# A change to a kernel

A Trainium2 kernel in raw Bass. Each change is traced through the code before it is run; then its result is given, and at the end why.

## The inputs

From the reference program:

~~~python
D_MODEL = 1024
BATCH = 1
SEQ = 256
DEPTH = 2
N_EVEN = (DEPTH + 1) // 2
N_ODD = DEPTH // 2
A_QK_DIM = 64
A_V_DIM = 2 * A_QK_DIM
A_WIDTH = D_MODEL // 2
A_HEADS = A_WIDTH // A_V_DIM
ROPE_DIM = A_QK_DIM // 4
ROPE_THETA = 500000.0
Q_BLOCK = 128
B_WIDTH = D_MODEL // 2
B_HEADS = 8
B_HEAD_DIM = B_WIDTH // B_HEADS
CONV_WIDTH = 4
LRU_C = 8.0
IN_WIDTH = 3 * A_WIDTH + 2 * B_WIDTH
POOL_WINDOWS = (2, 4, 8, 16)
POOL_GROUPS = len(POOL_WINDOWS)
POOL_GROUP_DIM = D_MODEL // POOL_GROUPS
FFN_DIM = 2816
N_EXPERTS = 8
TOP_K = 2
EXPERT_DIM = 3584
NORM_EPS = 1e-6
SUBLN_EPS = 1e-5
DEPTH_2 = 1
GRID_W = 64
CTX_LEN = 256
CHUNK = 64
F_TINY = 1e-30
DN_HEADS = 4
DN_DK = 128
DN_DV = 128
DN_QK = DN_HEADS * DN_DK
DN_V = DN_HEADS * DN_DV
CONV_K = 3
HG_HEADS = 4
HG_DK = 128
HG_DV = 128
HG_K = HG_HEADS * HG_DK
HG_V = HG_HEADS * HG_DV
N_GROUPS = 4
EXPERTS_PER_GROUP = 8
N_EXPERTS_2 = N_GROUPS * EXPERTS_PER_GROUP
TOP_K_IN_GROUP = 2
D_EXPERT = D_MODEL // 2
MOE_BLOCK = 128
def setup_inputs(seed=0):
    out = dict(first_inputs(seed))
    for name, value in second_inputs(seed + 1).items():
        if name != "x":
            out[name + "_2"] = value
    return out
def setup_inputs(seed=0):
    import zlib
    import numpy as np
    out = dict(_drawn_inputs(seed))
    spreads = {}
    factors = {'rg_ba': 8.0,
     'rg_bx': 8.0,
     'ctx_2': 4.888,
     'c_ctx_2': 8.0,
     'b_ada_2': 3.017,
     'g_mix_2': 8.0,
     'g_ffn_2': 5.401,
     'g_final_2': 7.408,
     'dn_norm_g_2': 8.0,
     'hg_norm_g_2': 8.0,
     'b_router_grp_2': 8.0,
     'b_router_exp_2': 35.772}
    for name, (base, spread) in spreads.items():
        noise = np.random.default_rng([zlib.crc32(name.encode()), seed]).standard_normal(out[name].shape)
        drawn = base * np.exp(spread * noise) if base else spread * noise
        out[name] = jnp.asarray(drawn.astype(out[name].dtype))
    for name, factor in factors.items():
        out[name] = (out[name] * factor).astype(out[name].dtype)
    return out
~~~

## The kernel

This version passes the check below. Parts that the changes do not touch are left out, as marked.

~~~python
import math
from contextlib import ExitStack
import numpy as np
import concourse.bass as bass
from concourse import mybir
F32 = mybir.dt.float32
ALU = mybir.AluOpType
ACT = mybir.ActivationFunctionType
AX = mybir.AxisListType
P = 128
D = 1024
KC = D // P
S = 256
NT = S // P
H = 4
# ... lines 16 to 22 left out
NSLOT = 6
SLOT = 4096
LEVELS = (1, 2, 4, 8, 16, 32, 64)
BIG = 1.0e30
LN_TINY = 1e-30
C_ID, C_ONE, C_LE, C_GE, C_IOTA = 0, 128, 256, 384, 512
# ... lines 29 to 37 left out
    at, out = 0, {}
# ... lines 39 to 105 left out
    s_, t_ = np.arange(S)[:, None], np.arange(S)[None, :]
# ... lines 107 to 110 left out
def build(nc, ins, out):
    ctx = ExitStack()
    with ctx:
# ... lines 114 to 128 left out
        def inc(name):
            if name not in shared:
                return sem(name)
            k = emitted[name] = emitted.get(name, 0) + 1
            group, value = place[name, k]
            emitted[group] = emitted.get(group, 0) + 1
            assert emitted[group] == value, (name, k)
            return sem(group)
        def at(name, value):
            if name not in shared:
                return sem(name), value
            group, total = place[name, value]
            return sem(group), total
        def sb(name, shape):
            return ctx.enter_context(nc.sbuf_tensor(name, shape, F32))
        ring = sb("ring", [P, NSLOT, SLOT])
# ... lines 145 to 154 left out
        arena = sb("arena", [P, NAR])
        ps = ctx.enter_context(nc.psum_tensor("ps", [P, 8, 512], F32))
        def area(off, *dims):
            n = int(np.prod(dims))
            assert off + n <= NAR, (off, dims)
            v = arena[:, off:off + n]
            if len(dims) == 2:
                return v.rearrange("p (a b) -> p a b", a=dims[0])
            if len(dims) == 3:
                return v.rearrange("p (a b c) -> p a b c", a=dims[0], b=dims[1])
            if len(dims) == 4:
                return v.rearrange("p (a b c d) -> p a b c d", a=dims[0], b=dims[1], c=dims[2])
            return v
        taken = [0]
        def sm(*dims):
            n = int(np.prod(dims))
            o = taken[0]
            taken[0] += n
            assert taken[0] <= 640
            v = small[:, o:o + n]
            if len(dims) == 2:
                v = v.rearrange("p (a b) -> p a b", a=dims[0])
            if len(dims) == 3:
                v = v.rearrange("p (a b c) -> p a b c", a=dims[0], b=dims[1])
            return v
        flat = ps[:, :, :].rearrange("p b n -> p (b n)")
        def bank(b, *dims):
            v = ps[:, b, :]
            if len(dims) == 2:
                v = ps[:, b, 0:dims[0] * dims[1]].rearrange("p (a b) -> p a b", a=dims[0])
            return v
        ident = table[:, C_ID:C_ID + P]
        ones = table[:, C_ONE:C_ONE + P]
        tri_le = table[:, C_LE:C_LE + P]
        tri_ge = table[:, C_GE:C_GE + P]
        iota = table[:, C_IOTA:C_IOTA + P]
        def level_mask(n, transposed):
            o = C_LVL + 256 * n + (P if transposed else 0)
            return table[:, o:o + P]
# ... lines 194 to 199 left out
        def over(ap, n):
            shape = list(ap.shape)
            return ap[..., None].to_broadcast(shape + [n])
        def rep(ap, m):
            return ap[:, None, :].to_broadcast([P, m, ap.shape[-1]])
# ... lines 205 to 250 left out
        ss, ms, lnv, rstd = sm(NT), sm(NT), sm(NT), sm(NT)
        lamv = area(16924, 4, 64)
        lams = sm(8)
        mx, smx, rsm = sm(8), sm(8), sm(8)
        o4, o4b, o4c = sm(4), sm(4), sm(4)
        nl, nl2, nl3 = sm(4), sm(4), sm(4)
        mx1, mx2, dm, e2_, g1_, g2_ = sm(NT), sm(NT), sm(NT), sm(NT), sm(NT), sm(NT)
        i1_ = sm(NT)
# ... lines 259 to 265 left out
        cmax, rnd, rndt = sm(1), sm(1), sm(1)
        rounds_i = [ctx.enter_context(nc.sbuf_tensor("rounds%d" % i, [P, 1], mybir.dt.int32)) for i in range(2)]
        mod = sm(48, 2)
        scT = [v[:, :].rearrange("p (k c) -> p k c", c=32) for v in (rowsA, rowsB)]
        gA, gC, gM = sm(KC), sm(KC), sm(KC)
# ... lines 271 to 278 stand in the diff
        cres = facc
        fgrow = area(15360, D)
        kF = area(0, 4, 512)
        kTok = area(2048, 4, H, P)
        vTok = area(4096, 4, H, P)
        qF = area(6144, 4, S)
        oF = area(7168, 4, S)
        xraw = area(8192, 4, 2, S + 2)
        kc = area(10256, 4, 512)
# ... lines 288 to 294 stand in the diff
        hq = area(0, 4, S)
        hv = area(1024, 4, 512)
        og = area(3072, 4, S)
# ... lines 298 to 350 left out
        while len(plan) % NSLOT:
            plan.append(("pad%d" % len(plan), None, 0, 0, ("down_done", 1)))
        M1 = len(plan)
        U1 = F1 // UW
        UNITS = E1 * U1
# ... lines 356 to 362 stand in the diff
        plan2 += [("brd", *rows("w_br_dn_2", 0, 4), ("br", 4)), ("brh", *rows("w_br_hg_2", 0, 4), ("br", 8))]
        plan2 += [("wo%d" % i, *cols("w_out_2", 512 * i), ("y2_ready", i + 1)) for i in range(2)]
        while len(plan2) % NSLOT:
            plan2.append(("padb%d" % len(plan2), None, 0, 0, ("y2_ready", 1)))
        P2 = M1 + 3 * UNITS
        M2 = P2 + len(plan2)
        number.update({e[0]: P2 + i for i, e in enumerate(plan2)})
        PAIRS = E2 // 2
# ... lines 371 to 382 stand in the diff
            return ring[:, i % NSLOT, 0:k * n].rearrange("p (k n) -> p k n", k=k)
        block = ctx.enter_context(nc.Block())
        @block.sync
        def _(sp):
            def load(i, before):
                _, src, k, n, _ = entry(i)
# ... lines 389 to 394 left out
            def stream_units(x, R, first):
                def fetch(t, e, w, j):
# ... lines 397 to 399 left out
                    sp.dma_start(ring[:, s_, :].rearrange("p (k n) -> p k n", k=k), src.rearrange("(k p) n -> p k n", p=P))\
# ... lines 401 to 488 left out
        def _(pe):
            mm = nc.tensor.matmul
            def take(name):
                i = number[name]
                _, src, k, n, _ = entry(i)
                pe.wait_ge(*at("loaded%d" % (i % NSLOT), 16 * (i // NSLOT + 1)))
                return slot(i, k, n)
            def chain(outp, pairs):
                n = len(pairs)
                for i, (l, r) in enumerate(pairs):
                    last = mm(outp, l, r, start=(i == 0), stop=(i == n - 1))
                return last
# ... lines 501 to 535 left out
            def units_round(x, R):
# ... lines 537 to 561 left out
                def expert(e, b, n0, h0):
# ... lines 563 to 575 left out
                    def turn(j):
                        pe.wait_ge(*at("m1_act", n0 + j + 1))
                        for r in range(3):
                            last = nc.tensor.transpose(ps[:, 2, r * P:(r + 1) * P], un_act[:, r, :], ident)
                        last.then_inc(inc("m1_T"), 1)
# ... lines 581 to 668 left out
            def routed_pairs():
# ... lines 670 to 673 left out
                chain(ps[:, 7, 2 * E:3 * E], [(ones, seli[:, 0, 0:E]), (ones, seli[:, 1, 0:E])]).then_inc(inc("rank2_sum"), 1)
# ... lines 675 to 681 left out
            def routed_units():
# ... lines 683 to 686 left out
                chain(ps[:, 7, 2 * E:3 * E], [(ones, seli[:, 0, 0:E]), (ones, seli[:, 1, 0:E])]).then_inc(inc("rank1_sum"), 1)
# ... lines 688 to 697 left out
            nc.tensor.transpose(ps[:, 7, 128:128 + NB], rowsB[0:NB, :], ident[0:NB, 0:NB]).then_inc(inc("colsT_ready"), 1)
# ... lines 699 to 829 left out
            for m in range(4):
                chain(ps[:, 4 + m, 0:S], [(w[:, k, m * P:(m + 1) * P], hTx[:, k, :]) for k in range(KC)])\
                    .then_inc(inc("k_proj"), 1)
            w = take("v")
            for m in range(4):
                chain(ps[:, m, :], [(w[:, k, m * P:(m + 1) * P], hT[:, k, :]) for k in range(KC)])\
                    .then_inc(inc("v2_proj"), 1)
# ... lines 837 to 841 left out
            last.then_inc(inc("q_proj"), 1)
# ... lines 843 to 852 left out
            for t in range(4):
                mm(ps[:, 7, t * 8:t * 8 + 4], tri_le, gdec[:, t, 0:4], start=True, stop=True)
                last = mm(ps[:, 7, t * 8 + 4:t * 8 + 8], tri_ge, gdec[:, t, 4:8], start=True, stop=True)
            last.then_inc(inc("gcs_sum"), 1)
            pe.wait_ge(*at("kF_ready", 1))
            for t in range(4):
                for h in range(H):
                    last = nc.tensor.transpose(ps[:, t, h * P:(h + 1) * P], kF[:, h, t * P:(t + 1) * P], ident)
# ... lines 861 to 865 left out
            for t in range(4):
                for h in range(H):
                    last = nc.tensor.transpose(ps[:, 4 + t, h * P:(h + 1) * P], vc[:, h, t * P:(t + 1) * P], ident)
            last.then_inc(inc("vT_ready"), 1)
            pe.wait_ge(*at("kTok_ready", 1))
            pe.wait_ge(*at("q_sq", 1))
            for i in range(2):
                last = mm(ps[:, i, :], ones, sq[:, 2 * i:2 * i + 2, 0:S], start=True, stop=True)
# ... lines 874 to 956 stand in the diff
                last = chain(ps[:, m // 2, (m % 2) * S:(m % 2 + 1) * S],
                             [(w[:, k, m * P:(m + 1) * P], hTx[:, k, :]) for k in range(KC)])
            last.then_inc(inc("zd_proj"), 1)
            pe.wait_ge(*at("o_sq", 1))
            for i in range(2):
                last = mm(ps[:, 2 + i, :], ones, rs[:, 2 * i:2 * i + 2, :], start=True, stop=True)
            last.then_inc(inc("o_ss"), 1)
            w = take("hq")
            for m in range(4):
                last = chain(ps[:, 4 + m // 2, (m % 2) * S:(m % 2 + 1) * S],
                             [(w[:, k, m * P:(m + 1) * P], hTx[:, k, :]) for k in range(KC)])
            last.then_inc(inc("hq_proj"), 1)
            for d in range(2):
# ... lines 970 to 974 left out
                for m in range(4):
                    last = chain(ps[:, 4 + m, :], [(w[:, k, m * P:(m + 1) * P], hT[:, k, :]) for k in range(KC)])
# ... lines 977 to 1035 left out
                for t in range(NT):
                    for h in range(H):
                        pairs = [(hv[:, t, h * P:(h + 1) * P], attT[:, t, h, :]), (Sg[:, h, :], qe[:, h, t * P:(t + 1) * P])]
# ... lines 1039 to 1090 left out
        def _(ve):
            V = nc.vector
            def done(ins_, name="ve_step"):
                count[name] = count.get(name, 0) + 1
                ins_.then_inc(inc(name), 1)
                ve.wait_ge(*at(name, count[name]))
# ... lines 1097 to 1417 left out
            for m in range(4):
                ve.wait_ge(*at("k_proj", m + 1))
# ... lines 1420 to 1422 left out
            for m in range(4):
                ve.wait_ge(*at("v2_proj", m + 1))
# ... lines 1425 to 1427 left out
            ve.wait_ge(*at("q_proj", 1))
# ... lines 1429 to 1434 left out
            done(V.tensor_tensor(gdec, ba[:, :, 8:16], rep(dtb, 4), ALU.add), "g_pre")
            ve.wait_ge(*at("sp_ln", 1))
            done(V.tensor_scalar(gdec, gdec, 0.0, None, ALU.max))
            done(V.tensor_tensor(gdec, gdec, spa, ALU.add))
            done(V.scalar_tensor_tensor(gdec, gdec, -1.0, rep(alog, 4), ALU.mult, ALU.mult), "gdec_ready")
            ve.wait_ge(*at("gcs_sum", 1))
            done(V.tensor_copy(gcs, ps[:, 7, 0:32].rearrange("p (t n) -> p t n", t=4)), "gcs_ready")
            ve.wait_ge(*at("egc_ready", 1))
            done(V.tensor_tensor(bg, beta, egc, ALU.mult), "bg_ready")
            ve.wait_ge(*at("k_rs", 1))
            done(V.tensor_tensor(kF, kc, sq, ALU.mult), "kF_ready")
            ve.wait_ge(*at("vT_ready", 1))
            for t in range(4):
                last = V.tensor_copy(vTok[:, t, :, :], bank(4 + t, 4, P))
# ... lines 1449 to 1512 stand in the diff
                ve.wait_ge(*at("z_silu", i + 1))
                done(V.tensor_tensor(dst, src_of(rs), src_of(zs), ALU.mult), "y_gated")
            gated(0, oF, colB("dn_norm_g_2"), oF, lambda v: v)
            done(V.tensor_tensor(lbl, colB("hg_lb_logits_2", 0, 4), colB("hg_lb_logits_2", 0, 4), ALU.subtract), "lb_shift")
# ... lines 1517 to 1519 left out
            done(V.tensor_tensor(lb, lbw, lbw, ALU.subtract))
            done(V.tensor_scalar(omlb, lb, -1.0, 1.0, ALU.mult, ALU.add))
            for d in range(2):
# ... lines 1523 to 1532 left out
                step = 1 if d == 0 else -1
                for h in range(H):
                    for q_ in range(2):
                        o_ = (ggx, ggc)[q_][:, h, ::step]
# ... lines 1537 to 1577 left out
                for t in range(NT):
                    o_ = og[:, :, t * P:(t + 1) * P]
# ... lines 1580 to 1650 left out
        def _(ac):
            def act(*a, **k):
                return nc.scalar.activation(*a, **k)
            def done(ins_, name="ac_step"):
                count[name] = count.get(name, 0) + 1
                ins_.then_inc(inc(name), 1)
                ac.wait_ge(*at(name, count[name]))
            def norm(i, src=res, need=None):
                name, value = need or ("res_ready", i)
                ac.wait_ge(*at(name, value))
# ... lines 1661 to 1666 left out
            def route(i):
                ac.wait_ge(*at("top%d_diff" % i, 1))
                done(act(e2_, dm, ACT.Exp), "top%d_exp" % i)
                ac.wait_ge(*at("rounds%d_ready" % i, 1))
            def units_round(x, R):
                G_ = E1 + 1
                def turned(g, b):
                    ac.wait_ge(*at("m1_gath", R * G_ + g + 1))
                    act(un_GcT[:, b, 0:4, :].rearrange("p i q -> p (i q)"), ps[:, 7, :], ACT.Copy)
                    ac.wait_ge(*at("m1_xg", R * G_ + g + 1))
                    act(un_GcT[:, b, 4:6, :], ps[:, 5:7, 4 * C1:512], ACT.Copy).then_inc(inc("m1_gcT"), 1)
                gate = flat[:, 0:3 * S].rearrange("p (r m n) -> p r m n", r=3, m=2)[:, :, 0, :]
                turned(0, 0)
                with ac.Fori(0, E1 // 2) as p:
                    for b in range(2):
# ... lines 1682 to 1691 left out
                        act(ysb[:, 0:3 * S], flat[:, 3 * 512:3 * 512 + 3 * S], ACT.Copy).then_inc(inc("m1_y"), 1)
# ... lines 1693 to 1698 left out
            def pairs_round(x, R):
                G_ = PAIRS + 1
                def turned(g, b):
                    ac.wait_ge(*at("m2_gath", R * G_ + g + 1))
                    act(GcT[:, b, :, :], ps[:, 7, 0:NT * P].rearrange("p (t q) -> p t q", t=NT), ACT.Copy).then_inc(inc("m2_gcT"), 1)
                turned(0, 0)
                with ac.Fori(0, PAIRS // 2) as q:
                    for b in range(2):
# ... lines 1707 to 1711 left out
                        act(pr_actT, ps[:, 0, :].rearrange("p (c q) -> p c q", c=4), ACT.Copy).then_inc(inc("m2_aT"), 1)
                        turned(p + 1, 1 - b)
                        ac.wait_ge(*at("m2_dn", n))
                        act(ysb.rearrange("p (c n) -> p c n", c=2), ps[:, 4:6, :], ACT.Copy).then_inc(inc("m2_y"), 1)
# ... lines 1716 to 1749 left out
            def mod_rows(i0, i1):
                for i in range(i0, i1):
# ... lines 1752 to 1754 left out
                    act(modrow[:, i % 2, :], ps[:, 5 + i % 2, :], ACT.Copy).then_inc(inc("mod_row"), 1)
# ... lines 1756 to 1802 left out
            done(act(beta, ba[:, :, 0:8], ACT.Sigmoid), "ba_read")
            done(act(alog, alog, ACT.Exp))
            done(act(spa, gdec, ACT.Abs))
            done(act(spa, spa, ACT.Exp, scale=-1.0))
# ... lines 1807 to 1809 left out
            done(act(sq, sq, ACT.Exp, scale=-0.5), "k_rs")
            ac.wait_ge(*at("gcs_ready", 1))
            done(act(egc, gcs, ACT.Exp), "egc_ready")
            ac.wait_ge(*at("kT_ready", 1))
            done(act(kTok, ps[:, 0:4, :].rearrange("p t (h q) -> p t h q", h=H), ACT.Copy), "kTok_ready")
            done(act(sq[:, :, 0:S], qc, ACT.Square), "q_sq")
# ... lines 1816 to 1844 stand in the diff
            done(act(zs, ps[:, 0:2, :].rearrange("p b (h q) -> p (b h) q", h=2), ACT.Silu), "z_silu")
            ac.wait_ge(*at("o_ss", 1))
            done(act(rs, ps[:, 2:4, :].rearrange("p b (h q) -> p (b h) q", h=2), ACT.Ln, scale=1.0 / P, bias=epsc))
            done(act(rs, rs, ACT.Exp, scale=-0.5), "rs_done")
            ac.wait_ge(*at("lb_shift", 1))
            done(act(lbe, lbl, ACT.Exp), "lb_exp")
            ac.wait_ge(*at("hq_proj", 1))
            ac.wait_ge(*at("y_gated", 1))
            for h in range(H):
                last = act(hq[:, h, :].rearrange("p (c r) -> p c r", r=4), permuted(ps[:, 4 + h // 2, (h % 2) * S:(h % 2 + 1) * S]), ACT.Silu)
            done(last, "hq_ready")
            for d in range(2):
# ... lines 1857 to 1859 left out
                for h in range(H):
                    for dst, sign in ((ff, 1.0), (kk, -1.0)):
                        act(dst[:, h, 0:S].rearrange("p (c r) -> p c r", r=4), permuted(ps[:, 4 + h, 0:S]), ACT.Sigmoid, scale=sign)
                        last = act(dst[:, h, S:2 * S], ps[:, 4 + h, S:2 * S], ACT.Sigmoid, scale=sign)
# ... lines 1864 to 1882 left out
                for l in range(8):
# ... lines 1884 to 1886 left out
                    act(w_[:, :, d, :], w_[:, :, d, :], ACT.Exp, scale=-1.0).then_inc(inc("W_exp"), 1)
# ... lines 1888 to 1909 left out
        def _(po):
            G = nc.gpsimd
            po.dma_start(res[:, :, :], ins["x"][0].rearrange("(t p) d -> p t d", p=P)).then_inc(inc("x_in"), 16)
            po.dma_start(table[:, :], ins["k_table"]).then_inc(inc("table_in"), 16)
            po.dma_start(const1, ins["k_table1"]).then_inc(inc("table1_in"), 16)
            for i, name in enumerate(("lam_q1", "lam_q2", "lam_k1", "lam_k2")):
                po.dma_start(lamv[:, i, :], ins[name].to_broadcast([P, 64])).then_inc(inc("lam_in"), 16)
            po.wait_ge(*at("hT_ready", 1))
            G.memset(wgate, 0.0).then_inc(inc("wgate_zero"), 1)
            po.wait_ge(*at("wgate_zero", 1))
            for g, name in enumerate(("rg_wa", "rg_wx")):
                for h in range(8):
                    o = 64 * (h % 2)
                    po.dma_start(wgate[o:o + 64, g, h // 2, o:o + 64], ins[name][0, h]).then_inc(inc("wgate_in"), 16)
            po.wait_ge(*at("act_ready", 1))
            po.dma_start(cres, ins["ctx_2"][0].rearrange("(t p) d -> p t d", p=P)).then_inc(inc("ctx_in"), 16)
            po.dma_start(rw1, ins["router_w"][0].rearrange("(k p) e -> p k e", p=P)).then_inc(inc("router1_in"), 16)
            po.dma_start(brow, ins["pool_scale"].to_broadcast([P, D])).then_inc(inc("pool_scale_in"), 16)
            po.dma_start(fgrow, ins["final_g"][None, :].to_broadcast([P, D])).then_inc(inc("fgrow_in"), 16)
            po.dma_start(wba[:, :, :], ins["w_in_2"][0, :, 2048:2064].rearrange("(k p) n -> p k n", p=P)).then_inc(inc("wba_in"), 16)
            po.dma_start(alog, ins["dn_a_log_2"][0].rearrange("a b -> (a b)")[None, :].to_broadcast([P, 8])).then_inc(inc("dt_in"), 16)
            po.dma_start(dtb, ins["dn_dt_bias_2"][0].rearrange("a b -> (a b)")[None, :].to_broadcast([P, 8])).then_inc(inc("dt_in"), 16)
            po.wait_ge(*at("bg_ready", 1))
# ... lines 1933 to 1958 stand in the diff
            last.then_inc(inc("hxp_ready"), 1)
            for d in range(2):
                for l in range(8):
                    b = 1 << l
                    if l == 0:
                        po.wait_ge(*at("gg_ready", d + 1))
                    elif l == 1:
                        po.wait_ge(*at("kdT_ready", d + 1))
                    else:
                        po.wait_ge(*at("W_ready", 8 * d + l - 1))
                    g_ = ggx.rearrange("p h (n c) -> p (h n) c", c=2 * b)
                    mid = g_[:, :, b - 1 + d:b + d].to_broadcast([P, H * S // (2 * b), 2 * b])
                    G.tensor_tensor(W2[l % 2].rearrange("p h (n c) -> p (h n) c", c=2 * b), g_, mid, ALU.subtract)\
                        .then_inc(inc("Wd_ready"), 1)
            po.wait_ge(*at("res_ready", 6))
            with nc.allow_non_contiguous_dma(reason="router columns"):
                po.dma_start(wre[:, :, 0:4], ins["w_router_grp_2"][0].rearrange("(k p) n -> p k n", p=P)).then_inc(inc("router2_in"), 16)
                po.dma_start(wre[:, :, 4:36], ins["w_router_exp_2"][0].rearrange("(k p) n -> p k n", p=P)).then_inc(inc("router2_in"), 16)
            po.dma_start(brt[:, 0:4], ins["b_router_grp_2"].to_broadcast([P, 4])).then_inc(inc("router2_in"), 16)
            po.dma_start(brt[:, 4:36], ins["b_router_exp_2"].to_broadcast([P, 32])).then_inc(inc("router2_in"), 16)
            po.dma_start(glrow, ins["g_final_2"][None, :].to_broadcast([P, D])).then_inc(inc("glrow_in"), 16)
# ... lines 1980 to 2001 left out
~~~

## The check

Each version is built for the chip and then run in the instruction-level simulator with its race detector on. The run must end, and the outputs must be finite and agree with the reference within bounds. A version can fail by a data race, a semaphore race, a deadlock, NaN or inf, wrong values, a read of memory that it has not written, or a refusal by the build. The simulator fills memory that was never written with NaN and refuses most reads of bytes that still belong to an earlier tile.

## Change 1, to the kernel above

~~~diff
--- before.py
+++ after.py
@@ -271,8 +271,8 @@
         alog, dtb = sm(8), sm(8)
         beta, gdec, gcs, egc, bg = sm(4, 8), sm(4, 8), sm(4, 8), sm(4, 8), sm(4, 8)
         spa = sm(4, 8)
-        kdl = [sm(H) for _ in range(2)]
-        egl = [sm(H) for _ in range(2)]
+        kdl = [[sm(H) for _ in range(2)] for _ in range(2)]
+        egl = [[sm(H) for _ in range(2)] for _ in range(2)]
         lbl, lbe, lbw, lb, omlb = sm(H), sm(H), sm(H), sm(H), sm(H)
         gsum, gmx, gprob = sm(NT), sm(NT), sm(NT)
         hTc = hT[:, :, S:2 * S]
@@ -288,7 +288,10 @@
         sq = area(12304, 4, 512)
         vc = area(14352, 4, 512)
         qc = area(16400, 4, S)
-        WK = [[area(8192 + 4608 * d + 512 * i, H, P) for i in range(9)] for d in range(2)]
+        spare = ring[:, 0:3, :].rearrange("p s n -> p (s n)")
+        def work(g, o):
+            return area(8192 + o, H, P) if g == 0 else spare[:, o:o + 512].rearrange("p (a b) -> p a b", a=H)
+        WK = [[[work(g, 4608 * d + 512 * i) for i in range(9)] for d in range(2)] for g in range(2)]
         Sd = [area(17408 + 512 * d, H, P) for d in range(2)]
         zs = area(8192, 4, S)
         rs = area(9216, 4, S)
@@ -356,7 +359,7 @@
         number = {e[0]: i for i, e in enumerate(plan)}
         COL = {"k": 512, "v": 1024, "q": 0, "zd": 1536, "hq": 2064, "f0": 2576, "hi": 3600, "f1": 3088, "hz": 4112,
                "gd0": 4624, "gd1": 5136, "gh0": 5648, "gh1": 6160}
-        READ = {"k": ("k_proj", 4), "v": ("v2_proj", 4), "q": ("q_proj", 1), "zd": ("zd_proj", 1), "hq": ("hq_proj", 1),
+        READ = {"k": ("S_ready", 8), "v": ("S_ready", 8), "q": ("S_ready", 8), "zd": ("zd_proj", 1), "hq": ("hq_proj", 1),
                 "hi": ("hi_proj", 1), "f0": ("f_proj", 1), "f1": ("f_proj", 2), "hz": ("hz_proj", 1),
                 "gd0": ("gate_proj", 1), "gd1": ("gate_proj", 2), "gh0": ("gate_proj", 3), "gh1": ("gate_proj", 4)}
         plan2 = [(n, *cols("w_in_2", c), READ[n]) for n, c in COL.items()]
@@ -371,12 +374,18 @@
         def entry(i):
             return plan[i] if i < M1 else plan2[i - P2]
         TILE = ((2, 3, 0, 1), (3, 2, 1, 0))
-        def p1_count(s_, d, l):
-            return 12 * s_ + 2 * (l - 1) + d + 1
-        def aoff_count(s_, d, l):
-            return 12 * s_ + 2 * (l - 1) + d + 1
-        def tu_count(s_, d, l):
-            return 14 * s_ + 2 * l + d + 1
+        FIRST = (0, 6, 12, 18)
+        GRAM, INV, HALF, UPDATE, KEY, VALUE, STATE = 0, 1, 2, 8, 9, 10, 11
+        def in_tick(k):
+            return [(s_, k - FIRST[s_]) for s_ in range(4) if GRAM <= k - FIRST[s_] <= STATE]
+        def levels(k):
+            return [(s_, p - HALF) for s_, p in in_tick(k) if HALF < p <= UPDATE]
+        def level_count(s_, d, l):
+            return 12 * (s_ // 2) + 2 * (l - 1) + d + 1
+        def t_count(s_, d, l):
+            return 12 * (s_ // 2) + 2 * l + d + 1
+        def u_count(s_, d, l):
+            return 14 * (s_ // 2) + 2 * l + d + 1
         def permuted(ap):
             return ap.rearrange("p (r c) -> p c r", r=4)
         def slot(i, k, n):
@@ -874,83 +883,105 @@
             last.then_inc(inc("q_ss"), 1)
             pe.wait_ge(*at("qF_ready", 1))
             pe.wait_ge(*at("vTok_ready", 1))
-            for s_ in range(4):
-                x_part = s_ >= 2
-                for d in range(2):
-                    n, b = 2 * s_ + d, 4 * d
-                    t = TILE[d][s_]
-                    tri = (tri_le, tri_ge)[d]
+            def banks(s_, d):
+                b = 4 * (s_ % 2) + 2 * d
+                return ps[:, b, :].rearrange("p (h n) -> p h n", h=H), ps[:, b + 1, :].rearrange("p (h n) -> p h n", h=H)
+            def gram(s_, d):
+                n, t = 2 * s_ + d, TILE[d][s_]
+                bx, by = banks(s_, d)
+                if s_ >= 2:
+                    pe.wait_ge(*at("S_ready", n - 3))
+                for h in range(H):
+                    kf = kF[:, h, t * P:(t + 1) * P]
+                    mm(bx[:, h, :], kf, kf, start=True, stop=True)
+                for h in range(H):
+                    last = mm(by[:, h, :], gdec[:, t, 4 * d + h:4 * d + h + 1].to_broadcast([P, P]), (tri_le, tri_ge)[d],
+                              start=True, stop=True)
+                last.then_inc(inc("gram"), 1)
+            def turn(s_, d):
+                n = 2 * s_ + d
+                A, (bx, by) = WK[s_ % 2][d][0], banks(s_, d)
+                pe.wait_ge(*at("A_ready", n + 1))
+                pe.wait_ge(*at("eR", n + 1))
+                for h in range(H):
+                    last = nc.tensor.transpose(by[:, h, :], A[:, h, :], ident)
+                last.then_inc(inc("At_ready"), 1)
+            def product(s_, d, l):
+                g = s_ % 2
+                Ao, T, (bx, by) = WK[g][d][2 + l % 2], WK[g][d][4], banks(s_, d)
+                pe.wait_ge(*at("Aoff%d_ready" % g, level_count(s_, d, l)))
+                pe.wait_ge(*at("T%d_ready" % g, t_count(s_, d, l - 1)))
+                for h in range(H):
+                    last = mm(bx[:, h, :], Ao[:, h, :], T[:, h, :], start=True, stop=True)
+                last.then_inc(inc("P%d_ready" % g), 1)
+            def step(s_, d, l):
+                g = s_ % 2
+                T, U, P1, (bx, by) = WK[g][d][4], WK[g][d][5], WK[g][d][6], banks(s_, d)
+                pe.wait_ge(*at("P%d_copied" % g, level_count(s_, d, l)))
+                pe.wait_ge(*at("U%d_ready" % g, u_count(s_, d, l - 1)))
+                if l < len(LEVELS) - 1:
+                    for h in range(H):
+                        mm(bx[:, h, :], U[:, h, :], P1[:, h, :], start=True, stop=True)
+                for h in range(H):
+                    last = mm(by[:, h, :], P1[:, h, :], U[:, h, :], start=True, stop=True)
+                last.then_inc(inc("TU%d_step" % g), 1)
+            def key(s_, d):
+                n, g, t = 2 * s_ + d, s_ % 2, TILE[d][s_]
+                U, kbg, (bx, by) = WK[g][d][5], WK[g][d][0], banks(s_, d)
+                pe.wait_ge(*at("U%d_ready" % g, u_count(s_, d, 6)))
+                pe.wait_ge(*at("ops_ready", n + 1))
+                for h in range(H):
+                    last = mm(bx[:, h, :], kbg[:, h, :], U[:, h, :], start=True, stop=True)
+                last.then_inc(inc("wT_dn"), 1)
+                if s_ >= 2:
+                    for h in range(H):
+                        last = mm(by[:, h, :], kF[:, h, t * P:(t + 1) * P], qF[:, h, t * P:(t + 1) * P], start=True, stop=True)
+                    last.then_inc(inc("kq_dn"), 1)
+            def value(s_, d):
+                n, g = 2 * s_ + d, s_ % 2
+                U, nw, vb, (bx, by) = WK[g][d][5], WK[g][d][2], WK[g][d][3], banks(s_, d)
+                pe.wait_ge(*at("nw_ready", n + 1))
+                if s_ >= 2:
+                    pe.wait_ge(*at("attT_dn", n - 3))
+                if s_:
+                    pe.wait_ge(*at("S_ready", n - 1))
+                for h in range(H):
+                    pairs = [(U[:, h, :], vb[:, h, :])]
                     if s_:
-                        pe.wait_ge(*at("S_ready", n - 1))
+                        pairs.append((nw[:, h, :], Sd[d][:, h, :]))
+                    last = chain(by[:, h, :], pairs)
+                last.then_inc(inc("vnew"), 1)
+            def state(s_, d):
+                n, g = 2 * s_ + d, s_ % 2
+                kd, vn, qe_, at_, (bx, by) = WK[g][d][1], WK[g][d][4], WK[g][d][7], WK[g][d][8], banks(s_, d)
+                pe.wait_ge(*at("vn_ready", n + 1))
+                if s_ >= 2:
                     for h in range(H):
-                        kf = kF[:, h, t * P:(t + 1) * P]
-                        mm(ps[:, b, h * P:(h + 1) * P], kf, kf, start=True, stop=True)
-                    for h in range(H):
-                        last = mm(ps[:, b + 1, h * P:(h + 1) * P], gdec[:, t, 4 * d + h:4 * d + h + 1].to_broadcast([P, P]), tri,
-                                  start=True, stop=True)
-                    if x_part:
-                        for h in range(H):
-                            last = mm(ps[:, b + 2, h * P:(h + 1) * P], kF[:, h, t * P:(t + 1) * P], qF[:, h, t * P:(t + 1) * P],
-                                      start=True, stop=True)
-                    last.then_inc(inc("gram"), 1)
-                for d in range(2):
-                    n, b = 2 * s_ + d, 4 * d
-                    A = WK[d][0]
-                    pe.wait_ge(*at("A_ready", n + 1))
-                    for h in range(H):
-                        last = nc.tensor.transpose(ps[:, b, h * P:(h + 1) * P], A[:, h, :], ident)
-                    last.then_inc(inc("At_ready"), 1)
-                for l in range(1, len(LEVELS)):
+                        chain(by[:, h, :], [(Sd[d][:, h, :], qe_[:, h, :]), (vn[:, h, :], at_[:, h, :])])
+                for h in range(H):
+                    last = mm(bx[:, h, :], kd[:, h, :], vn[:, h, :], start=True, stop=True)
+                last.then_inc(inc("dS_ready"), 1)
+            for k in range(FIRST[3] + STATE + 1):
+                for s_, l in levels(k):
                     for d in range(2):
-                        m = (2 * s_ + d) * 6 + l
-                        pe.wait_ge(*at("Aoff_ready", aoff_count(s_, d, l)))
-                        pe.wait_ge(*at("TU_ready", tu_count(s_, d, l - 1)))
-                        if l == 1:
-                            pe.wait_ge(*at("A_ready", 2 * s_ + d + 1))
-                            if x_part:
-                                pe.wait_ge(*at("attT_dn", 2 * (s_ - 2) + d + 1))
-                            pe.wait_ge(*at("eR", 2 * s_ + d + 1))
-                        Ao, T = WK[d][2 + l % 2], WK[d][4]
-                        for h in range(H):
-                            last = mm(ps[:, 4 * d + 1, h * P:(h + 1) * P], Ao[:, h, :], T[:, h, :], start=True, stop=True)
-                        last.then_inc(inc("P1_ready"), 1)
+                        product(s_, d, l)
+                for s_, p in in_tick(k):
                     for d in range(2):
-                        pe.wait_ge(*at("P1_copied", p1_count(s_, d, l)))
-                        P1, U, T = WK[d][6], WK[d][5], WK[d][4]
-                        if l < len(LEVELS) - 1:
-                            for h in range(H):
-                                mm(ps[:, 4 * d + 2, h * P:(h + 1) * P], U[:, h, :], P1[:, h, :], start=True, stop=True)
-                        for h in range(H):
-                            last = mm(ps[:, 4 * d + 3, h * P:(h + 1) * P], P1[:, h, :], U[:, h, :], start=True, stop=True)
-                        last.then_inc(inc("TU_step"), 1)
-                for d in range(2):
-                    n, b = 2 * s_ + d, 4 * d
-                    U, kbg, nw, vb = WK[d][5], WK[d][6], WK[d][2], WK[d][3]
-                    pe.wait_ge(*at("TU_ready", tu_count(s_, d, 6)))
-                    pe.wait_ge(*at("kbg_ready", n + 1))
-                    for h in range(H):
-                        last = mm(ps[:, b + 1, h * P:(h + 1) * P], kbg[:, h, :], U[:, h, :], start=True, stop=True)
-                    last.then_inc(inc("wT_dn"), 1)
-                for d in range(2):
-                    n, b = 2 * s_ + d, 4 * d
-                    U, nw, vb = WK[d][5], WK[d][2], WK[d][3]
-                    pe.wait_ge(*at("nw_ready", n + 1))
-                    for h in range(H):
-                        pairs = [(U[:, h, :], vb[:, h, :])]
-                        if s_:
-                            pairs.append((nw[:, h, :], Sd[d][:, h, :]))
-                        last = chain(ps[:, b + 2, h * P:(h + 1) * P], pairs)
-                    last.then_inc(inc("vnew"), 1)
-                for d in range(2):
-                    n, b = 2 * s_ + d, 4 * d
-                    vn, kd, qe_, at_ = WK[d][4], WK[d][1], WK[d][7], WK[d][8]
-                    pe.wait_ge(*at("vn_ready", n + 1))
-                    if x_part:
-                        for h in range(H):
-                            last = chain(ps[:, b + 3, h * P:(h + 1) * P], [(Sd[d][:, h, :], qe_[:, h, :]), (vn[:, h, :], at_[:, h, :])])
-                    for h in range(H):
-                        last = mm(ps[:, b, h * P:(h + 1) * P], kd[:, h, :], vn[:, h, :], start=True, stop=True)
-                    last.then_inc(inc("dS_ready"), 1)
+                        if p == GRAM:
+                            gram(s_, d)
+                        elif p == KEY:
+                            key(s_, d)
+                        elif p == VALUE:
+                            value(s_, d)
+                        elif p == STATE:
+                            state(s_, d)
+                for s_, l in levels(k):
+                    for d in range(2):
+                        step(s_, d, l)
+                for s_, p in in_tick(k):
+                    if p == INV:
+                        for d in range(2):
+                            turn(s_, d)
             w = take("zd")
             pe.wait_ge(*at("S_ready", 8))
             for m in range(4):
@@ -1449,64 +1480,85 @@
             done(last, "vTok_ready")
             ve.wait_ge(*at("q_rs", 1))
             done(V.scalar_tensor_tensor(qF, qc, P ** -0.5, sq[:, :, 0:S], ALU.mult, ALU.mult), "qF_ready")
-            for s_ in range(4):
-                x_part = s_ >= 2
-                for d in range(2):
-                    n, b, t = 2 * s_ + d, 4 * d, TILE[d][s_]
-                    A, dl, D_, DT, eR = WK[d][0], WK[d][1], WK[d][6], WK[d][8], WK[d][7]
-                    last_tok = (P - 1, 0)[d]
-                    gc4 = gcs[:, t, 4 * d:4 * d + 4]
-                    ve.wait_ge(*at("gram", n + 1))
-                    R = bank(b + 1, 4, P)
-                    V.tensor_tensor(kdl[d], R[:, :, last_tok], gc4, ALU.subtract)
-                    done(V.tensor_tensor(dl, R, over(gc4, P), ALU.subtract))
-                    if x_part:
-                        V.tensor_scalar(DT, dl, 0.0, None, ALU.min)
-                    done(V.tensor_scalar(D_, dl, 0.0, None, ALU.max), "D_pre")
-                for d in range(2):
-                    n, b, t = 2 * s_ + d, 4 * d, TILE[d][s_]
-                    A, D_, DT = WK[d][0], WK[d][6], WK[d][8]
-                    ve.wait_ge(*at("D_exp", n + 1))
-                    for h in range(H):
-                        last = V.scalar_tensor_tensor(A[:, h, :], ps[:, b, h * P:(h + 1) * P], beta[:, t, 4 * d + h:4 * d + h + 1],
-                                                      D_[:, h, :], ALU.mult, ALU.mult)
-                    done(last, "A_ready")
-                    if x_part:
-                        done(V.tensor_tensor(DT, DT, bank(b + 2, 4, P), ALU.mult))
-                        done(V.tensor_tensor(DT, DT, rep((tri_le, tri_ge)[d], 4), ALU.mult), "attT_dn")
-                    T, tmp = WK[d][4], WK[d][6]
-                    done(V.tensor_tensor(tmp, A, rep(level_mask(0, d == 1), 4), ALU.mult))
-                    done(V.tensor_tensor(T, rep(ident, 4), tmp, ALU.subtract))
-                for d in range(2):
-                    At, U, tmp = WK[d][1], WK[d][5], WK[d][6]
-                    ve.wait_ge(*at("At_copied", 2 * s_ + d + 1))
-                    done(V.tensor_tensor(tmp, At, rep(level_mask(0, d == 0), 4), ALU.mult))
-                    done(V.tensor_tensor(U, rep(ident, 4), tmp, ALU.subtract), "TU_ready")
-                for l in range(1, len(LEVELS)):
-                    for d in range(2):
-                        T, U = WK[d][4], WK[d][5]
-                        ve.wait_ge(*at("TU_step", p1_count(s_, d, l)))
-                        if l < len(LEVELS) - 1:
-                            V.tensor_tensor(T, T, bank(4 * d + 2, 4, P), ALU.subtract)
-                        done(V.tensor_tensor(U, U, bank(4 * d + 3, 4, P), ALU.subtract), "TU_ready")
-                for d in range(2):
-                    ve.wait_ge(*at("vnew", 2 * s_ + d + 1))
-                    done(V.tensor_copy(WK[d][4], bank(4 * d + 2, 4, P)), "vn_ready")
-                for d in range(2):
-                    n, b, t = 2 * s_ + d, 4 * d, TILE[d][s_]
-                    ve.wait_ge(*at("dS_ready", n + 1))
-                    if x_part:
+            def banks(s_, d):
+                b = 4 * (s_ % 2) + 2 * d
+                return bank(b, 4, P), bank(b + 1, 4, P)
+            def gram(s_, d):
+                n, g, t = 2 * s_ + d, s_ % 2, TILE[d][s_]
+                dl, D_, DT, R = WK[g][d][1], WK[g][d][6], WK[g][d][8], banks(s_, d)[1]
+                last_tok = (P - 1, 0)[d]
+                gc4 = gcs[:, t, 4 * d:4 * d + 4]
+                ve.wait_ge(*at("gram", n + 1))
+                V.tensor_tensor(kdl[g][d], R[:, :, last_tok], gc4, ALU.subtract)
+                done(V.tensor_tensor(dl, R, over(gc4, P), ALU.subtract))
+                if s_ >= 2:
+                    V.tensor_scalar(DT, dl, 0.0, None, ALU.min)
+                done(V.tensor_scalar(D_, dl, 0.0, None, ALU.max), "D_pre")
+            def start_T(s_, d):
+                n, g, t = 2 * s_ + d, s_ % 2, TILE[d][s_]
+                A, T, D_, bx = WK[g][d][0], WK[g][d][4], WK[g][d][6], banks(s_, d)[0]
+                ve.wait_ge(*at("D_exp", n + 1))
+                for h in range(H):
+                    last = V.scalar_tensor_tensor(A[:, h, :], bx[:, h, :], beta[:, t, 4 * d + h:4 * d + h + 1],
+                                                  D_[:, h, :], ALU.mult, ALU.mult)
+                done(last, "A_ready")
+                done(V.tensor_tensor(D_, A, rep(level_mask(0, d == 1), 4), ALU.mult))
+                done(V.tensor_tensor(T, rep(ident, 4), D_, ALU.subtract), "T%d_ready" % g)
+            def start_U(s_, d):
+                g = s_ % 2
+                At, U, tmp = WK[g][d][1], WK[g][d][5], WK[g][d][6]
+                ve.wait_ge(*at("At_copied", 2 * s_ + d + 1))
+                done(V.tensor_tensor(tmp, At, rep(level_mask(0, d == 0), 4), ALU.mult))
+                done(V.tensor_tensor(U, rep(ident, 4), tmp, ALU.subtract), "U%d_ready" % g)
+            def step(s_, d, l):
+                g = s_ % 2
+                T, U, (bx, by) = WK[g][d][4], WK[g][d][5], banks(s_, d)
+                ve.wait_ge(*at("TU%d_step" % g, level_count(s_, d, l)))
+                if l < len(LEVELS) - 1:
+                    V.tensor_tensor(T, T, bx, ALU.subtract).then_inc(inc("T%d_ready" % g), 1)
+                V.tensor_tensor(U, U, by, ALU.subtract).then_inc(inc("U%d_ready" % g), 1)
+            def attend(s_, d):
+                g, DT, by = s_ % 2, WK[s_ % 2][d][8], banks(s_, d)[1]
+                ve.wait_ge(*at("kq_dn", 2 * (s_ - 2) + d + 1))
+                done(V.tensor_tensor(DT, DT, by, ALU.mult))
+                V.tensor_tensor(DT, DT, rep((tri_le, tri_ge)[d], 4), ALU.mult).then_inc(inc("attT_dn"), 1)
+            def value(s_, d):
+                ve.wait_ge(*at("vnew", 2 * s_ + d + 1))
+                V.tensor_copy(WK[s_ % 2][d][4], banks(s_, d)[1]).then_inc(inc("vn_ready"), 1)
+            def state(s_, d):
+                n, g, t = 2 * s_ + d, s_ % 2, TILE[d][s_]
+                bx, by = banks(s_, d)
+                ve.wait_ge(*at("dS_ready", n + 1))
+                if s_ == 0:
+                    done(V.tensor_copy(Sd[d], bx), "S_ready")
+                else:
+                    ve.wait_ge(*at("eR", n + 1))
+                    if s_ >= 2:
                         o_ = oF[:, :, t * P:(t + 1) * P]
                         if s_ == 2:
-                            V.tensor_copy(o_, bank(b + 3, 4, P))
+                            V.tensor_copy(o_, by)
                         else:
-                            V.tensor_tensor(o_, o_, bank(b + 3, 4, P), ALU.add)
-                    if s_ == 0:
-                        done(V.tensor_copy(Sd[d], bank(b, 4, P)), "S_ready")
-                    else:
-                        ve.wait_ge(*at("eR", n + 1))
-                        done(V.tensor_tensor(Sd[d], Sd[d], over(egl[d], P), ALU.mult))
-                        done(V.tensor_tensor(Sd[d], Sd[d], bank(b, 4, P), ALU.add), "S_ready")
+                            V.tensor_tensor(o_, o_, by, ALU.add)
+                    done(V.tensor_tensor(Sd[d], Sd[d], over(egl[g][d], P), ALU.mult))
+                    done(V.tensor_tensor(Sd[d], Sd[d], bx, ALU.add), "S_ready")
+            for k in range(FIRST[3] + STATE + 1):
+                for s_, p in in_tick(k):
+                    for d in range(2):
+                        if p == GRAM:
+                            gram(s_, d)
+                        elif p == INV:
+                            start_T(s_, d)
+                        elif p == HALF:
+                            start_U(s_, d)
+                        elif p == KEY and s_ >= 2:
+                            attend(s_, d)
+                        elif p == VALUE:
+                            value(s_, d)
+                        elif p == STATE:
+                            state(s_, d)
+                for s_, l in levels(k):
+                    for d in range(2):
+                        step(s_, d, l)
             def gated(i, o_, g_, dst, src_of):
                 ve.wait_ge(*at("rs_done", i + 1))
                 done(V.scalar_tensor_tensor(rs, rs, g_, o_, ALU.mult, ALU.mult))
@@ -1816,29 +1868,41 @@
             ac.wait_ge(*at("q_ss", 1))
             done(act(sq[:, :, 0:S], ps[:, 0:2, :].rearrange("p b (h q) -> p (b h) q", h=2), ACT.Ln, bias=epsc))
             done(act(sq[:, :, 0:S], sq[:, :, 0:S], ACT.Exp, scale=-0.5), "q_rs")
-            for s_ in range(4):
-                x_part = s_ >= 2
-                for d in range(2):
-                    n, b = 2 * s_ + d, 4 * d
-                    D_, DT, eR = WK[d][6], WK[d][8], WK[d][7]
-                    last_tok = (P - 1, 0)[d]
-                    ac.wait_ge(*at("D_pre", n + 1))
-                    act(D_, D_, ACT.Exp, scale=-1.0)
-                    if x_part:
-                        act(DT, DT, ACT.Exp)
-                    done(act(kdl[d], kdl[d], ACT.Exp), "D_exp")
-                    act(egl[d], bank(b + 1, 4, P)[:, :, last_tok], ACT.Exp)
-                    done(act(eR, bank(b + 1, 4, P), ACT.Exp), "eR")
-                for d in range(2):
-                    ac.wait_ge(*at("At_ready", 2 * s_ + d + 1))
-                    done(act(WK[d][1], bank(4 * d, 4, P), ACT.Copy), "At_copied")
-                for l in range(1, len(LEVELS)):
+            def banks(s_, d):
+                b = 4 * (s_ % 2) + 2 * d
+                return bank(b, 4, P), bank(b + 1, 4, P)
+            def gram(s_, d):
+                n, g = 2 * s_ + d, s_ % 2
+                D_, DT, eR, R = WK[g][d][6], WK[g][d][8], WK[g][d][7], banks(s_, d)[1]
+                ac.wait_ge(*at("D_pre", n + 1))
+                act(D_, D_, ACT.Exp, scale=-1.0)
+                if s_ >= 2:
+                    act(DT, DT, ACT.Exp)
+                act(kdl[g][d], kdl[g][d], ACT.Exp).then_inc(inc("D_exp"), 1)
+                act(egl[g][d], R[:, :, (P - 1, 0)[d]], ACT.Exp)
+                act(eR, R, ACT.Exp).then_inc(inc("eR"), 1)
+            def turned(s_, d):
+                ac.wait_ge(*at("At_ready", 2 * s_ + d + 1))
+                act(WK[s_ % 2][d][1], banks(s_, d)[1], ACT.Copy).then_inc(inc("At_copied"), 1)
+            def product(s_, d, l):
+                g = s_ % 2
+                ac.wait_ge(*at("P%d_ready" % g, level_count(s_, d, l)))
+                act(WK[g][d][6], banks(s_, d)[0], ACT.Copy).then_inc(inc("P%d_copied" % g), 1)
+            def key(s_, d):
+                ac.wait_ge(*at("wT_dn", 2 * s_ + d + 1))
+                act(WK[s_ % 2][d][2], banks(s_, d)[0], ACT.Copy, scale=-1.0).then_inc(inc("nw_ready"), 1)
+            for k in range(FIRST[3] + STATE + 1):
+                for s_, l in levels(k):
                     for d in range(2):
-                        ac.wait_ge(*at("P1_ready", p1_count(s_, d, l)))
-                        done(act(WK[d][6], bank(4 * d + 1, 4, P), ACT.Copy), "P1_copied")
-                for d in range(2):
-                    ac.wait_ge(*at("wT_dn", 2 * s_ + d + 1))
-                    done(act(WK[d][2], bank(4 * d + 1, 4, P), ACT.Copy, scale=-1.0), "nw_ready")
+                        product(s_, d, l)
+                for s_, p in in_tick(k):
+                    for d in range(2):
+                        if p == GRAM:
+                            gram(s_, d)
+                        elif p == INV:
+                            turned(s_, d)
+                        elif p == KEY:
+                            key(s_, d)
             ac.wait_ge(*at("S_ready", 8))
             done(act(rs, oF, ACT.Square), "o_sq")
             ac.wait_ge(*at("zd_proj", 1))
@@ -1933,26 +1997,46 @@
             po.wait_ge(*at("vTok_ready", 1))
             po.wait_ge(*at("kTok_ready", 1))
             po.wait_ge(*at("qF_ready", 1))
-            for s_ in range(4):
-                for l in range(1, len(LEVELS)):
+            def offs(s_, d, l):
+                g = s_ % 2
+                if l <= 2:
+                    po.wait_ge(*at("At_copied", 2 * s_ + d + 1))
+                else:
+                    po.wait_ge(*at("P%d_ready" % g, level_count(s_, d, l - 2)))
+                G.tensor_tensor(WK[g][d][2 + l % 2], WK[g][d][1], rep(level_mask(l, d == 0), 4), ALU.mult)\
+                    .then_inc(inc("Aoff%d_ready" % g), 1)
+            def key_decayed(s_, d):
+                g, t = s_ % 2, TILE[d][s_]
+                po.wait_ge(*at("T%d_ready" % g, t_count(s_, d, 0)))
+                G.tensor_tensor(WK[g][d][0], kTok[:, t, :, :], over(bg[:, t, 4 * d:4 * d + 4], P), ALU.mult)
+            def key_to_end(s_, d):
+                g, t = s_ % 2, TILE[d][s_]
+                po.wait_ge(*at("Aoff%d_ready" % g, level_count(s_, d, 6)))
+                po.wait_ge(*at("eR", 2 * s_ + d + 1))
+                G.tensor_tensor(WK[g][d][1], kTok[:, t, :, :], over(kdl[g][d], P), ALU.mult)
+                if s_ >= 2:
+                    G.tensor_tensor(WK[g][d][7], qF[:, :, t * P:(t + 1) * P], WK[g][d][7], ALU.mult)
+            def value_scaled(s_, d):
+                g, t = s_ % 2, TILE[d][s_]
+                po.wait_ge(*at("P%d_ready" % g, level_count(s_, d, 5)))
+                G.tensor_tensor(WK[g][d][3], vTok[:, t, :, :], over(beta[:, t, 4 * d:4 * d + 4], P), ALU.mult).then_inc(inc("ops_ready"), 1)
+            for k in range(FIRST[3] + STATE + 1):
+                for s_, l in levels(k):
                     for d in range(2):
-                        if l == 1:
-                            po.wait_ge(*at("At_copied", 2 * s_ + d + 1))
-                        if l >= 3:
-                            po.wait_ge(*at("P1_ready", p1_count(s_, d, l - 2)))
-                        G.tensor_tensor(WK[d][2 + l % 2], WK[d][1], rep(level_mask(l, d == 0), 4), ALU.mult)\
-                            .then_inc(inc("Aoff_ready"), 1)
-                for d in range(2):
-                    n, t = 2 * s_ + d, TILE[d][s_]
-                    po.wait_ge(*at("TU_step", p1_count(s_, d, 6)))
-                    G.tensor_tensor(WK[d][3], vTok[:, t, :, :], over(beta[:, t, 4 * d:4 * d + 4], P), ALU.mult)
-                    po.wait_ge(*at("Aoff_ready", 12 * s_ + 12))
-                    G.tensor_tensor(WK[d][1], kTok[:, t, :, :], over(kdl[d], P), ALU.mult)
-                    if s_ >= 2:
-                        po.wait_ge(*at("eR", n + 1))
-                        G.tensor_tensor(WK[d][7], qF[:, :, t * P:(t + 1) * P], WK[d][7], ALU.mult)
-                    G.tensor_tensor(WK[d][6], kTok[:, t, :, :], over(bg[:, t, 4 * d:4 * d + 4], P), ALU.mult).then_inc(inc("kbg_ready"), 1)
-                    po.wait_ge(*at("kbg_ready", n + 1))
+                        if l <= 4:
+                            offs(s_, d, l + 2)
+                for s_, p in in_tick(k):
+                    for l in (1, 2):
+                        for d in range(2):
+                            if p == HALF:
+                                offs(s_, d, l)
+                    for d in range(2):
+                        if p == HALF + 1:
+                            key_decayed(s_, d)
+                        elif p == HALF + 5:
+                            key_to_end(s_, d)
+                        elif p == HALF + 6:
+                            value_scaled(s_, d)
             po.wait_ge(*at("S_ready", 8))
             for k in range(KC):
                 last = G.tensor_copy(hxp[:, k, :].rearrange("p (c r) -> p c r", r=4), permuted(hT[:, k, 0:S]))
~~~

### Trace

1. The diff, hunk by hunk.
- `kdl` and `egl` become per group and direction, 16 more words of `small`.
- `WK` gains a group index; group 1 lies in `spare`, ring slots 0 to 2.
- `READ` for k, v, q becomes `("S_ready", 8)`.
- The count helpers become `level_count`, `t_count` and `u_count`, with ticks over `FIRST = (0, 6, 12, 18)`.
- PE, DVE, ACT and GpSimd loops become tick schedules. PSUM banks are `4 * (s_ % 2) + 2 * d` and the next one. Semaphores become per group (Aoff, T, U, P ready, P copied, TU step), with `kq_dn` and `ops_ready` added.

2. Space. The largest offset in `spare` is 4608 + 8·512 + 512 = 9216 words, against 3·4096 = 12288. The 16 extra words of `small` meet the 640 assert, but some `sm` calls are left out, as are the semaphore total and the `place` table. No finding there.

3. Does a weight load land in `spare` during the solve? Padding makes M1 a multiple of 6, and 3·UNITS = 3·E1·U1 is also one if E1 is even, as `Fori(0, E1 // 2)` suggests. Then k, v, q occupy slots 0, 1, 2, while zd, hq, f0 take 3, 4, 5. The next users, hi, f1, hz, follow `READ` of k, v, q, now S_ready 8. PE asks for hi only after the solve, so no cycle arises. PE's reads of the q weights end before `q_proj`, which DVE waits for before its first group 1 write. Closed, subject to the left-out `load`.

4. Counts. Group 0 at s_=0 emits Aoff 1..12 in l, d order: l=1 and 2 at p=2, then l=3..6 at p=3..6. `level_count(0,1,6)` = 12 and `level_count(2,0,1)` = 13. T gets one start and five steps per direction, 12 per solve: `t_count(2,0,0)` = 13. U gets 14: `u_count(0,1,6)` = 14 and `u_count(2,0,0)` = 15. All agree.

5. `done(..., "T%d_ready" % g)` counts only its own calls, while `step` increments the same name directly. At s_=2, `done` therefore waits for 3 when the value is already at least 12. Does that expose T or U to a stale read? The next reader of T is PE, waiting for 13, and DVE's `step` follows PE's `TU0_step`. U at s_=2 is likewise waited for as 15 by PE's `step`. The weak self-wait closes for T and U; the scratch tile needs its own look in step 8.

6. Deadlock. At tick 6, PE runs product(0,4), gram(1), step(0,4); DVE runs gram(1), step(0,4); ACT runs product(0,4), gram(1). At tick 7, PE's turn(1) comes last and waits for `A_ready`, which DVE gives before step(0,5). At tick 9, key(0) waits for `ops_ready`, given by GpSimd at p=8 after `P0_ready` level 5. At tick 12, gram(2) needs S_ready 1 and 2, emitted at tick 11. At tick 29 the last `state` ends with S_ready 8. Each wait points to an earlier tick or an earlier place in the same tick.

7. PSUM. `turn` writes `by` after `A_ready` and `eR`. Product l=1 overwrites the Gram in `bx` after T_ready, which follows DVE's A reads. Step l overwrites `bx` after `P%d_copied` and `by` after ACT's At copy. That copy precedes the P copy on ACT's FIFO, so completion of the latter follows. `key` writes kq into `by` after U level 6; `value` overwrites it after `attT_dn`. `state` writes after `vn_ready`, itself after `nw_ready` and `vnew`. The groups use disjoint banks 0–3 and 4–7. Closed.

8. The scratch tile `WK[g][d][6]` has three roles: D_, `tmp` in `start_U`, and P1. `start_U` does
`done(V.tensor_tensor(tmp, At, rep(level_mask(0, d == 0), 4), ALU.mult))`
and then
`done(V.tensor_tensor(U, rep(ident, 4), tmp, ALU.subtract), "U%d_ready" % g)`.
ACT's `product` writes the same tile with
`act(WK[g][d][6], banks(s_, d)[0], ACT.Copy)`
after only `P%d_ready`. Does `P0_ready` = 1 imply that `start_U(0,0)` has finished?

PE's product at l=1 waits for `Aoff0_ready` ≥ 1 and `T0_ready` ≥ `t_count(0,0,0)` = 1. T0_ready 1 is given at tick 1 by `start_T`, before `start_U` at tick 2. Aoff0 1 comes from GpSimd's `offs`, whose wait for l ≤ 2 is `At_copied` ≥ 1, the same event that releases `start_U`. GpSimd therefore waits for nothing from `start_U`. PE's U wait, `u_count(s_, d, l - 1)`, stands in `step`, later in the tick and after `P%d_copied`. ACT's earlier calls in tick 1 are `turned`, ending with At_copied; tick 2 gives ACT nothing for s_=0.

So after At_copied = 1 two chains run free of each other:
- DVE: write tmp, then read tmp into U.
- GpSimd Aoff, PE product, ACT copy into tmp.

Both touch bytes 2048·6 onward of the group 0, d=0 work area at arena word 8192. The removed loop made PE wait for `TU_ready` at `tu_count(s_, d, l - 1)`, incremented after U, ahead of this product; the split into T and U drops that edge.

9. Could another path restore it? For d=1 the PE waits are Aoff0 2 and T0_ready 2, both again free of U. The `done` on U holds only DVE. At s_=1, tick 9, the product precedes `key(0)` on PE; PE's step(0,6) at tick 8 waits for U level 5, emitted by DVE at the end of tick 7, also before `start_U(1)` at tick 8. No later signal covers it. The Trainium skill's overview says the engines run in parallel and synchronise only through semaphores, so program position on DVE gives ACT nothing. The race stands.

10. Other tile reuse, briefly. `key_decayed` overwrites A after T_ready and after GpSimd has waited At_copied, hence after PE's transpose. `key_to_end` overwrites At after Aoff 6 and after later levels, whose P depends on U steps, so DVE's At read is over. vb overwrites the odd Ao after P level 5. nw overwrites the even Ao after PE's level 6 product. Those close.

11. Ranking: the unordered DVE access and ACT write of `WK[g][d][6]` appears first at s_=0, d=0, level 1, and recurs for every solve. In time the DVE pair may well finish first, so values might survive, but nothing orders them and the race detector should report it. No earlier fault was found. The forecast is a data race.

Verdict before the run: it fails with a data race (chance of passing: 10 in 100).

### Result

The version failed with a data race.

~~~text
RaceCondition: Single-core race (core 0)
WRITE(arena) without proper synchronization with prior op READ(arena) which is DVE instruction #442, but this WRITE is only synchronized with DVE instructions through #438.
Prior Instruction I-10618 : DVE TensorTensor wait:S[ve_step]>=90 out=[dt.float32@arena_set+10752:[[18700, 128], [1, 512]]] in=[dt.float32@table_set:[[2432, 128], [0, 4], [1, 128]], dt.float32@arena_set+11264:[[18700, 128], [1, 512]]] op=AluOpType.subtract  update:S[U0_ready]++1
Current Instruction I-12403 : ACT Activation wait:S[P0_ready]>=1 out=[dt.float32@arena_set+11264:[[18700, 128], [1, 512]]] in=[dt.float32@ps_set:[[4096, 128], [1, 512]], 0, 1, 0] func=ActivationFunctionType.Copy  update:S[P0_copied]++1
~~~

## Trying a fix

Step 8 found this fault. DVE #442, `update:S[U0_ready]++1`, is `start_U` reading arena+11264, `WK[0][0][6]`. ACT's P1 copy writes it after `P0_ready` 1, synchronized with DVE only through #438. At level 1, `product` must wait for U as well as T.

~~~diff
--- before.py
+++ after.py
@@ -912,4 +912,6 @@
                 pe.wait_ge(*at("Aoff%d_ready" % g, level_count(s_, d, l)))
                 pe.wait_ge(*at("T%d_ready" % g, t_count(s_, d, l - 1)))
+                if l == 1:
+                    pe.wait_ge(*at("U%d_ready" % g, u_count(s_, d, 0)))
                 for h in range(H):
                     last = mm(bx[:, h, :], Ao[:, h, :], T[:, h, :], start=True, stop=True)
~~~

`P%d_ready` at level 1 now follows the last read of `tmp`, for both groups and directions. The counts are 1, 2 and then 15, 16, the same that `step` already waits for. `start_U` runs one tick earlier and needs only the transpose before it, so no cycle appears. No space or semaphore is added. The remaining risk is a second race hidden behind the first; recounting the printed tiles and banks found none. Chance of passing: 88 in 100.

The patched version passed the check.

The run confirms that the level 1 wait closes the reported race and that no second fault lay behind it in the simulator; the patched version was not run on a chip. The patch cures the fault. It gives up the overlap of the level 1 matmuls with `start_U`. A level 1 wait on `U%d_ready` in ACT's `product`, before its copy, would order the tile and keep that overlap; no run tested it.

## Why change 1 failed

The rule comes from the message and the Trainium skill's overview: engines synchronise only through semaphores, and unsynchronised access to the same memory is a real hazard. Before the change, PE's level 1 product waited for `TU_ready`, which was raised only after U. A chip has the same missing order and could corrupt U; whether timing would expose it is not run.

The trace in hindsight. Steps 8 and 9 decided it and hold. The recurrence that step 11 forecasts fits the ticks recounted: `start_U` at 2, 8, 14 and 20, level 1 at 3, 9, 15 and 21, with PE's product first in its tick. The run stopped at the first pair, so the later ones are not run. Step 3 rested on the left-out `load` and on E1 being even, step 2 on left-out `sm` calls. The patched version's pass settles, for the simulator, the open points on space and the weight ring of steps 2 and 3, and it agrees with the findings on deadlock and PSUM of steps 6 and 7.

To carry over. When one ready semaphore is split in two so that a consumer can start earlier, list every tile that the later half still reads or writes, and check that whoever next overwrites what it reads, or reads or overwrites what it writes, waits, directly or through a chain, for that half.
